# A change to a kernel

A Trainium2 kernel in raw Bass. Each change is traced through the code before it is run; then its result is given, and at the end why.

## The inputs

From the reference program:

~~~python
D_MODEL = 1024
BATCH = 1
SEQ = 512
DEPTH = 1
CONV_CH = D_MODEL
CONV_WIDTH = 31
HEAD_DIM = 64
N_Q_HEADS = 16
N_KV_HEADS = 2
GROUP = N_Q_HEADS // N_KV_HEADS
ATTN_W = N_Q_HEADS * HEAD_DIM
KV_W = N_KV_HEADS * HEAD_DIM
WINDOW = 128
BLOCK = 128
ROPE_THETA = 10000.0
PEER_HEADS = 8
N_KEYS = 128
N_EXPERTS = N_KEYS * N_KEYS
PEER_DKEY = 256
PEER_DHALF = PEER_DKEY // 2
PEER_TOPK = 16
PEER_CHUNK = 128
IN_COLS = 2 * CONV_CH + ATTN_W + 2 * KV_W + 2 * D_MODEL
EPS = 1e-6
NEG = -1e30
PLE_DIM = 256
D_FF = 2816
GLA_HEADS = 4
GLA_DK = 128
GLA_DV = 256
GLA_LOWRANK = 16
GLA_TAU = 16.0
GLA_CHUNK = 64
DSA_HEADS = 8
DSA_LATENT = 128
IDX_HEADS = 8
IDX_DIM = 64
TOPK_MAX = 256
Q_BLOCK = 128
REL_BUCKETS = 32
REL_MAX_DIST = 128
D_IN = sum(IN_SIZES)
_drawn_inputs = setup_inputs
def setup_inputs(seed=0):
    out = dict(first_inputs(seed))
    for name, value in second_inputs(seed + 1).items():
        if name != "x":
            out[name + "_2"] = value
    return out
def setup_inputs(seed=0):
    import zlib
    import numpy as np
    out = dict(_drawn_inputs(seed))
    spreads = {}
    factors = {'norm1_g': 4.358,
     'b_in': 5.183,
     'conv_b': 5.337,
     'conv_ln_g': 4.688,
     'conv_ln_b': 8.0,
     'attn_sinks': 8.0,
     'norm2_g': 5.932,
     'gla_alpha_b_2': 4.569,
     'gla_out_norm_2': 3.973,
     'ckv_norm_2': 6.699,
     'ffn2_norm_2': 3.331,
     'ple_norm_2': 6.674}
    for name, (base, spread) in spreads.items():
        noise = np.random.default_rng([zlib.crc32(name.encode()), seed]).standard_normal(out[name].shape)
        drawn = base * np.exp(spread * noise) if base else spread * noise
        out[name] = __import__('jax').numpy.asarray(drawn.astype(out[name].dtype))
    for name, factor in factors.items():
        out[name] = (out[name] * factor).astype(out[name].dtype)
    return out
~~~

## The kernel

This version passes the check below. Parts that the changes do not touch are left out, as marked.

~~~python
from contextlib import ExitStack
import numpy as np
import concourse.bass as bass
from concourse import mybir
F32 = mybir.dt.float32
BF16 = mybir.dt.bfloat16
F32R = mybir.dt.float32r
I32 = mybir.dt.int32
U32 = mybir.dt.uint32
ALU = mybir.AluOpType
ACT = mybir.ActivationFunctionType
AX = mybir.AxisListType
P = 128
S = 512
D = 1024
KT = D // P
NB = S // P
TAPS = 31
HEADS, HD = 16, 64
PH, NKEY, TOPK = 8, 128, 16
# ... lines 21 to 24 left out
GH, GDV = 4, 256
DH = 8
# ... lines 27 to 29 left out
TAKEN = -3e38
RING = 4
# ... lines 32 to 34 left out
STREAM = [
    ("glu", 16), ("q", 8), ("kv", 3), ("gates", 16), ("attn_o", 8), ("conv_out", 8), ("w_out", 8),
    ("peer_heads", 48), ("peer_u", 96), ("peer_v", 128),
    ("f1_in", 44), ("f1_out", 22),
    ("misc", 1), ("ik", 1), ("iq", 4), ("dkv", 1), ("gqk", 8), ("gv", 8), ("wide2", 32),
    ("gla_out", 8), ("dsa_out", 8), ("mix_out", 8),
    ("f2_in", 44), ("f2_out", 22), ("ple_proj", 2), ("ple_gate", 8),
]
START = {}
SLOTS = 0
# ... lines 45 to 51 stand in the diff
        for _i in range(_k):
            ORDINAL[START[_name] + _i] = len(ORDINAL)
COLS = [
    ("norm1", 8), ("b_glu", 16), ("b_q", 8), ("b_k", 2), ("b_gates", 16), ("conv_w", 8 * TAPS),
    ("conv_b", 8), ("ln_g", 8), ("ln_b", 8), ("norm2", 8), ("final1", 8), ("ffn1_n", 8),
# ... lines 57 to 65 left out
SQ = {"ident": 0, "mean": 128, "rot": 256, "iota": 384}
def tiles_of(slot):
    return slot.rearrange("p (k c) -> p k c", k=KT)
def view(ap, *dims):
    return bass.AP(tensor=ap.tensor, offset=ap.offset, ap=[ap.ap[0], *[list(d) for d in dims]])
def after(e, sem, n):
    if n > 0:
        e.wait_ge(sem, n)
def build(nc, a, out):
    ctx = ExitStack()
    def sb(c, name, shape, dt=F32):
        return c.enter_context(nc.sbuf_tensor(name, shape, dt))
    def sem(name):
        return ctx.enter_context(nc.semaphore("s_" + name))
    def sems(prefix, *names):
        return [sem(prefix + x) for x in names]
    def pair(c, shape, plain, rounded):
        with ExitStack() as here:
            x = sb(here, plain, shape, F32)
        return x, sb(c, rounded, shape, F32R)
    X = sb(ctx, "x_res", [P, KT, S])
    with ExitStack() as _a:
        H = sb(_a, "h_norm", [P, KT, S])
    with ExitStack() as _a:
        Hh = sb(_a, "h_norm_hi", [P, KT, S], F32R)
    Hl = sb(ctx, "h_low", [P, KT, S], F32R)
    ring = sb(ctx, "ring", [P, RING, D])
    cst = sb(ctx, "cst", [P, NCOLS])
    sq = sb(ctx, "squares_const", [P, 512])
    norm_sq = sb(ctx, "norm_sq", [P, 2, S])
    norm_r = sb(ctx, "norm_r", [P, S])
    root_warm = sb(ctx, "root_warm", [P, 1])
    PS = ctx.enter_context(nc.psum_tensor("ps", [P, 8, 512], F32))
    ident = sq[:, SQ["ident"]:SQ["ident"] + P]
    mean = sq[:, SQ["mean"]:SQ["mean"] + P]
    rot = sq[:, SQ["rot"]:SQ["rot"] + P]
    iota = sq[:, SQ["iota"]:SQ["iota"] + P]
    def c_(name, i=0):
        return cst[:, COL[name] + i:COL[name] + i + 1]
    arrive = [sem(f"slot{r}") for r in range(RING)]
    slot_done = sem("slot_done")
    s_hi, s_lo = sem("slot_hi"), sem("slot_lo")
# ... lines 108 to 110 left out
    n_sq, n_mm, n_root, n_inv, n_np, n_nh, n_h = sems(
# ... lines 112 to 115 left out
    def slot(e, n):
        e.wait_ge(arrive[n % RING], 16 * (n // RING + 1))
        return ring[:, n % RING, :]
    def slot_hi(e, parts, n, buffers):
        after(e, slot_done, n - buffers + 1)
        e.wait_ge(arrive[n % RING], 16 * (n // RING + 1))
        e.activation(parts[:, n % buffers, 0, :], ring[:, n % RING, :], ACT.Copy).then_inc(s_hi, 1)
    def slot_lo(e, parts, n, buffers):
        e.wait_ge(s_hi, ORDINAL[n] + 1)
        e.tensor_tensor(parts[:, n % buffers, 1, :], ring[:, n % RING, :],
                        parts[:, n % buffers, 0, :].bitcast(F32), ALU.subtract).then_inc(s_lo, 1)
# ... lines 127 to 129 left out
    def slot_tiles(e, parts, n, buffers):
        return [tiles_of(x) for x in slot_parts(e, parts, n, buffers)]
    def product3(e, psum, w2, k, x2, start, stop):
        for v, (wv, xv) in enumerate(THREE):
            mm = e.matmul(psum, w2[wv][:, k, :], x2[xv], start=start and v == 0, stop=stop and v == 2)
        return mm
    def norm_root_act(e, i, ready=None):
        e.activation(root_warm[:, :], c_("one"), ACT.Sqrt)
        for k in range(KT):
# ... lines 139 to 141 left out
            e.activation(norm_sq[:, k % 2, :], X[:, k, :], ACT.Square).then_inc(n_sq, 1)
# ... lines 143 to 161 left out
    def norm_parts_act(e, j, high, t):
        for k in range(KT):
            e.wait_ge(n_np, KT * j + k + 1)
            e.activation(high[:, k, :], t[:, k % t.shape[1], :], ACT.Copy).then_inc(n_nh, 1)
    def norm_parts_dve(e, j, gain, high, low, t, late=1):
        for k in range(KT + late):
            if k < KT:
                normed_row(e, t[:, k % t.shape[1], :], k, gain).then_inc(n_np, 1)
            if k >= late:
                m_ = k - late
                e.wait_ge(n_nh, KT * j + m_ + 1)
                e.tensor_tensor(low[:, m_, :], t[:, m_ % t.shape[1], :],
                                high[:, m_, :].bitcast(F32), ALU.subtract).then_inc(n_h, 1)
    def stream_sp(e):
        e.dma_start(cst[:, :], a["cols"]).then_inc(s_const, 16)
        e.dma_start(X[:, :, :], a["xT"].rearrange("(k p) s -> p k s", p=P)).then_inc(s_const, 16)
# ... lines 178 to 183 stand in the diff
            if 4 <= n - START["peer_heads"] < len(BEFORE_V) + 4:
                peer_sp_out(e, n - START["peer_heads"] - 4)
    m = ExitStack()
    with ExitStack() as last:
        q_hi = sb(last, "m1_merged_hi", [P, KT, S], F32R)
# ... lines 189 to 204 stand in the diff
    M = sb(m, "band_mask", [P, NB, 2 * P])
    qr = sb(m, "q_roped", [P, 2, S])
    Sb = sb(m, "scores", [P, 2, NB, 2 * P])
    pT = sb(m, "probs_T", [P, 2, 2 * NB, P])
    ra, rb = sb(m, "rope_a", [P, S]), sb(m, "rope_b", [P, S])
    osb = sb(m, "o_tokens", [P, NB, P])
    sinks = sb(m, "sinks", [P, HEADS])
    bv = sb(m, "b_v", [P, P])
# ... lines 213 to 216 left out
    m1_in, m1_pos, m1_zero, m1_ang, m1_trig = sems("m1_", "in", "positions", "zero", "angles", "trig")
    g1_gate, g1_done, q_out = sems("m1_", "glu_gate", "glu_done", "q_out")
    k_out, k_rot, k_cos, k_done, v_done = sems("m1_", "k_out", "k_rot", "k_cos", "k_done", "v_done")
# ... lines 220 to 233 stand in the diff
        for p in range(KT):
            for j in range(2):
                w2 = slot_tiles(e, w1, n_glu + 2 * p + j, 2)
                after(e, g1_done, p - 1)
# ... lines 238 to 244 stand in the diff
        for t in range(KT):
# ... lines 246 to 281 stand in the diff
                for n in range(NB):
                    mm = e.matmul(PS[:, 2 * h + n // 2, (n % 2) * 256:(n % 2) * 256 + 256],
                                  qr[:, b, n * P:(n + 1) * P], kz[:, g * 2 + h, n * P:(n + 2) * P],
# ... lines 285 to 287 left out
            for h in range(2):
                e.wait_ge(at_ex, 2 * t + h + 1)
                for c in range(2 * NB):
# ... lines 291 to 296 stand in the diff
                    for c in range(2):
# ... lines 298 to 339 stand in the diff
                    e.wait_ge(m1_merged, k + 1)
                mm = product3(e, PS[:, t % 4, :], w2, k, (q_hi[:, k, :], Q_lo[:, k, :]), k == 0,
                              k == KT - 1)
# ... lines 343 to 345 left out
    def mixer1_act(e):
        e.dma_start(rb[:, :].bitcast(I32), a["positions"].partition_broadcast(P)).then_inc(m1_pos, 16)
        e.dma_start(M[:, :, :], a["band_mask"]).then_inc(m1_in, 16)
        e.dma_start(sinks[:, :], a["sinks"].partition_broadcast(P)).then_inc(m1_in, 16)
        e.dma_start(bv[:, :], a["b_v"].partition_broadcast(P)).then_inc(m1_in, 16)
# ... lines 351 to 357 stand in the diff
        for p in range(KT):
            slot_hi(e, w1, n_glu + 2 * p + 1, 2)
            e.wait_ge(slot_done, n_glu + 2 * p + 1)
            after(e, g1_done, p - 1)
            e.activation(sig2[:, p % 2, :], PS[:, 2 * (p % 2), :], ACT.Sigmoid, bias=c_("b_glu", 2 * p))\
                .then_inc(g1_gate, 1)
            slot_hi(e, w1, n_glu + 2 * p + 2, 2)
        for t in range(KT):
            slot_hi(e, w1, n_q + t + 1, 2)
            e.wait_ge(slot_done, n_q + t + 1)
            e.activation(Q[:, t, :], PS[:, t % 4, :], ACT.Identity, bias=c_("b_q", t)).then_inc(q_out, 1)
        for j in range(2):
# ... lines 370 to 387 stand in the diff
                after(e, at_pv, 2 * t)
                bank = 0 if h else 4
# ... lines 390 to 422 stand in the diff
        e.memset(U[:, :, 0:TAPS - 1], 0.0)
        e.memset(kz[:, :, :], 0.0)
        e.memset(V[:, 0, :], 0.0).then_inc(m1_zero, 1)
        for n in range(n_g):
            slot_lo(e, w1, n, 2)
        e.wait_ge(m1_trig, 2)
# ... lines 429 to 456 stand in the diff
        e.wait_ge(m1_pos, 16)
        e.tensor_scalar(ra[:, :], rb[:, :].bitcast(I32), c_("inv_freq"), None, ALU.mult)
        for shift, dst in ((0.0, sin), (0.25, cos)):
            e.drain()
            e.tensor_scalar(dst[:, :], ra[:, :], 1.0 / TWO_PI, shift, ALU.mult, ALU.add)
            e.drain()
            e.tensor_scalar(dst[:, :], dst[:, :], MAGIC, None, ALU.add)
            e.drain()
            e.tensor_scalar(qr[:, 0, :], dst[:, :], MAGIC, None, ALU.subtract)
            e.drain()
            e.scalar_tensor_tensor(out=dst[:, :], in0=qr[:, 0, :], scalar=-6.28125, in1=ra[:, :],
                                   op0=ALU.mult, op1=ALU.add)
            for part in (-1.9350051879882812e-3, -3.01991598195675e-7):
                e.drain()
                e.scalar_tensor_tensor(out=dst[:, :], in0=qr[:, 0, :], scalar=part, in1=dst[:, :],
                                       op0=ALU.mult, op1=ALU.add)
            if shift:
                e.drain()
                e.tensor_scalar(dst[:, :], dst[:, :], TWO_PI / 4, None, ALU.add)
            e.drain()
# ... lines 477 to 501 stand in the diff
        e.wait_ge(m1_trig, 2)
        for j in range(2):
# ... lines 504 to 506 left out
            e.tensor_tensor(rb[:, :], PS[:, 4 + j, :], sin[:, :], ALU.mult)
            e.drain()
            for half in range(2):
                h = slice(64 * half, 64 * half + 64)
                e.tensor_tensor(kz[h, 2 * j + half, P:], qr[h, j, :], rb[h, :], ALU.add)\
                    .then_inc(k_done, 1)
        for g, t, b in HEAD_TILES:
            e.drain()
            e.wait_ge(at_rot, t + 1)
            e.tensor_tensor(rb[:, :], PS[:, 6, :], sin[:, :], ALU.mult)
# ... lines 517 to 522 stand in the diff
                e.scalar_tensor_tensor(
                    out=Sb[:, h, :, :].rearrange("p n k -> p (n k)"),
                    in0=PS[:, 2 * h:2 * h + 2, :].rearrange("p a b -> p (a b)"),
                    scalar=HD ** -0.5, in1=M[:, :, :].rearrange("p n k -> p (n k)"),
                    op0=ALU.mult, op1=ALU.add)
                e.drain()
                e.tensor_reduce(mx, Sb[:, h, :, :], AX.X, ALU.max)
                e.drain()
                e.tensor_scalar(nm, mx, sinks[:, 2 * t + h:2 * t + h + 1], -1.0, ALU.max, ALU.mult)
# ... lines 532 to 539 stand in the diff
                e.reciprocal(st[:, h, 5, :], st[:, h, 5, :])
                e.drain()
                e.wait_ge(at_pv, 2 * t + h + 1)
                if h == 0:
                    after(e, at_ot, t)
# ... lines 545 to 573 stand in the diff
                                   op0=ALU.mult, op1=ALU.add).then_inc(m1_added, 1)
        norm_root_dve(e, 1)
        stage_end(e, 1)
    m = ExitStack()
    p_lo = sb(m, "peer_x_lo", [P, KT, S], F32R)
    w2p = sb(m, "peer_slots", [P, 2, 2, D], F32R)
# ... lines 580 to 617 left out
    p_keys, p_ev, p_sc, p_top = sems("peer_", "keys", "evacuated", "scores", "top")
    t_gx, t_ge, t_tab, t_tt, t_tabT = sems("gate_", "shifted", "exp", "table", "turned", "table_T")
    w_hot, w_mm, w_ev = sems("w_", "one_hot", "product", "evacuated")
# ... lines 621 to 624 left out
    v_g, v_hi, v_lo, v_out, v_add = sems("v_", "gated", "gated_hi", "gated_lo", "out", "added")
# ... lines 626 to 630 left out
    TURN = UH * PH + 2
    GROUPS = S // WT
    PER = WBLK // WT
    def groups_after(j):
        first, last = TURN + 1, NKEY - 8
# ... lines 636 to 639 left out
    def peer_pe(e):
        e.wait_ge(p_keys, 16)
        for i, (kind, j) in enumerate(BEFORE_V):
# ... lines 643 to 648 left out
            w2 = slot_tiles(e, w2p, n_p + i, 2)
# ... lines 650 to 675 left out
        for j in range(NKEY):
            w2 = slot_parts(e, w2p, n_v + j, 2)
# ... lines 678 to 693 left out
    def peer_act(e):
# ... lines 695 to 698 left out
        for i, (kind, j) in enumerate(BEFORE_V):
            e.wait_ge(slot_done, n_p + i + 1)
            if kind == "q":
                after(e, p_sc, j - 1)
                e.activation(qh[:, j % 2, :], PS[:, i % 2, :], ACT.Copy).then_inc(p_ev, 1)
# ... lines 704 to 708 left out
            if kind == "u":
# ... lines 710 to 712 left out
                for g in groups_after(j):
# ... lines 714 to 717 left out
                    e.activation(view(W_out[:, b % 2, 0, g % PER * WT:], [WBLK, NKEY], [1, WT]),
                                 view(PS[:, 4 + g % 4, :], [1, NKEY], [P, WT]), ACT.Copy).then_inc(w_ev, 1)
# ... lines 720 to 725 left out
        for j in range(NKEY + 2):
            if j >= 2 and j < NKEY:
                e.wait_ge(slot_done, n_v + j - 1)
            if j < NKEY:
                e.wait_ge(v_g, j + 1)
                after(e, slot_done, n_v + j - GBUF + 1 if j >= GBUF else 0)
                e.activation(G_hi[:, j % GBUF, :], GV[:, j % GBUF, :], ACT.Copy).then_inc(v_hi, 1)
# ... lines 733 to 759 left out
    def peer_dve(e):
        norm_parts_dve(e, 1, "norm2", Hh, p_lo, p_normed)
        def top16(values, left, vals, index, n, taken=None):
# ... lines 763 to 765 left out
            for c in range(n):
                e.max_index(index[:, c, 0:8], vals[:, c, 0:8], values(c))
                ins = e.match_replace(left[:, c, :], vals[:, c, 0:8], values(c), TAKEN)
            if taken:
                ins.then_inc(taken, 1)
# ... lines 771 to 777 left out
        for h in range(PH):
            ks = slice(h * TOPK, (h + 1) * TOPK)
# ... lines 780 to 806 left out
        e.tensor_tensor(g2, g2, view(gsum[:, :], [1, NB * PH], [0, TOPK]), ALU.subtract).then_inc(t_gx, 1)
# ... lines 808 to 839 left out
        for j in range(NKEY + 1):
# ... lines 841 to 851 left out
            if j:
# ... lines 853 to 855 left out
                e.tensor_tensor(G_lo[:, i % GBUF, :], GV[:, i % GBUF, :], G_hi[:, i % GBUF, :].bitcast(F32),
                                ALU.subtract).then_inc(v_lo, 1)
        for d in range(KT):
# ... lines 859 to 862 left out
            e.tensor_tensor(X[:, d, :], PS[:, d, :], X[:, d, :], ALU.add).then_inc(v_add, 1)
# ... lines 864 to 867 left out
    f_gate, f_hidden, f_down, f_added = sems("ffn_", "gate", "hidden", "down", "added")
# ... lines 869 to 874 left out
                self.F = [sb(c, f"ffn{n}_hidden_{v}", [P, FT, S], F32R) for v in ("hi", "lo")]
# ... lines 876 to 881 left out
    def ffn_pe(e, f):
        for p in range(FT):
            for j in range(2):
                w2 = slot_tiles(e, f.parts, f.n0 + 2 * p + j, RING)
# ... lines 886 to 892 left out
        for r in range(FT):
            e.wait_ge(f.hidden, f.p0 + r + 1)
            w2 = slot_tiles(e, f.parts, f.nd + r, RING)
# ... lines 896 to 922 left out
    def ffn_dve(e, f):
# ... lines 924 to 934 left out
        for d in range(KT):
# ... lines 936 to 939 left out
            e.scalar_tensor_tensor(out=X[:, d, :], in0=PS[:, d, :], scalar=0.5, in1=X[:, d, :],
                                   op0=ALU.mult, op1=ALU.add).then_inc(f.added, 1)
# ... lines 942 to 954 left out
        att_hi = sb(last, "attended_hi", [P, KT, S], F32R)
        mg_hi = sb(last, "merged_hi", [P, KT, S], F32R)
    wide = sb(m, "wide2", [P, 32, S])
# ... lines 958 to 985 left out
    LO = [0, P, 3 * P, 6 * P, 10 * P]
    bias = sb(m, "bias_by_distance", [P, DH, S])
    qs = sb(m, "dq_static", [P, S])
    BS = sb(m, "bias_and_selection", [P, 10 * P])
    L = sb(m, "dsa_logits", [P, 10 * P])
# ... lines 991 to 999 left out
    b_mm, b_row, b_in, b_dram = sems("bias_", "product", "rows", "in", "dram")
    m2_in, m2_hd, m2_qk, m2_v, m2_decay, m2_wide = sems("m2_", "in", "evac", "qk", "v", "decay", "wide")
    c_root, c_sq, c_mm, c_nd, c_turn, c_tok = sems(
        "ckv_", "root", "square", "mean", "normed", "turned", "tokens")
    i_al, i_alo, i_ax, i_dot, i_rel, i_acc = sems(
        "ix_", "alpha", "alpha_out", "log", "dots", "relu", "sum")
    (l_b, l_d, l_e, l_q, l_k, l_s, l_p, l_el, l_kd, l_kt, l_ko, l_kv, l_st, l_o, l_or, l_on, l_ot,
     l_oo) = sems("gla_", "b", "diff", "exp", "q", "k", "scores", "picked", "el", "kd", "kdT",
                  "kd_out", "kv", "state", "o", "root", "o_norm", "oT", "o_out")
    s_bias, s_turn = sems("bias_", "tiles", "turned")
    s_silu, s_og, s_sg, s_y, s_mg, s_ad = sems(
        "m2_", "silu", "o_gated", "sigmoid", "gla_out", "merged", "added")
    (d_qs, d_bs, d_lg, d_l, d_nm, d_ex, d_nrm, d_tr, d_pt, d_pv, d_o, d_hi, d_lo) = sems(
# ... lines 1013 to 1018 left out
    def mixer2_pe(e):
# ... lines 1020 to 1041 left out
        e.matmul(PS[:, 7, :], mean, norm_sq[:, 0, :], start=True, stop=True).then_inc(c_mm, 1)
# ... lines 1043 to 1049 left out
        for x, (n, h) in enumerate(COMBOS):
            if x % 3 == 0:
                t = x // 3
                w2 = slot_tiles(e, w3, n_qk + t, 2)
# ... lines 1054 to 1068 left out
        for c in range(2):
            for kp in range(4):
                n_ = n_gv + 4 * c + kp
                w2 = [x.rearrange("p (k c) -> p k c", k=2) for x in slot_parts(e, w3, n_, 2)]
# ... lines 1073 to 1155 left out
        for t in range(KT):
            w2 = slot_tiles(e, w3b, n_do + t, 2)
# ... lines 1158 to 1164 left out
        for t in range(KT):
            w2 = slot_tiles(e, w3b, n_mo + t, 2)
# ... lines 1167 to 1176 left out
    def mixer2_act(e):
# ... lines 1178 to 1184 left out
        e.activation(gaT, PS[0:16, 0, :], ACT.Copy).then_inc(m2_hd, 1)
        e.activation(iw[:, :, :].rearrange("p n h -> p (n h)"), PS[:, 1, 0:32], ACT.Copy,
                     scale=8 ** -0.5).then_inc(m2_hd, 1)
        for j, dst in enumerate([ikT] + [iqT[:, t, :] for t in range(4)] + [ckvT[:, :]]):
            e.wait_ge(slot_done, nh + j + 2)
            e.activation(dst, PS[:, 2 + j, :], ACT.Copy).then_inc(m2_hd, 1)
        e.wait_ge(m2_hd, 8)
        e.activation(norm_sq[:, 0, :], ckvT[:, :], ACT.Square).then_inc(c_sq, 1)
        e.wait_ge(c_mm, 1)
        e.activation(norm_r[:, :], PS[:, 7, :], ACT.Sqrt, scale=float(KT), bias=c_("eps")).then_inc(c_root, 1)
        for h in range(GH):
            e.wait_ge(i_al, h + 1)
            ins = e.activation(la[:, h, :], PS[:, h, :], ACT.Identity, bias=c_("alpha_b", h))
        ins.then_inc(i_alo, 1)
        slot_hi(e, w3, n_qk, 2)
        e.wait_ge(b_mm, 1)
        for j in range(2):
            e.activation(rows_[:, j * 320:(j + 1) * 320], PS[0:DH, 4 + j, 0:320], ACT.Copy).then_inc(b_row, 1)
# ... lines 1203 to 1223 left out
        e.activation(ex, ex, ACT.Ln, bias=c_("one")).then_inc(i_ax, 1)
# ... lines 1225 to 1265 left out
        for h in range(DH):
            e.wait_ge(d_nm, h + 1)
            for n in range(NB):
                seg = L[:, LO[n]:LO[n + 1]]
                ins = e.activation(seg, seg, ACT.Exp, bias=dst_[:, 0, n:n + 1], accum_out=dst_[:, 1, n:n + 1])
# ... lines 1271 to 1284 left out
    def mixer2_pool(e):
# ... lines 1286 to 1295 left out
        def low(t):
# ... lines 1297 to 1299 left out
        for h in range(DH):
# ... lines 1301 to 1305 left out
            for n in range(NB):
                ins = e.tensor_tensor(BS[:, LO[n]:LO[n + 1]], bias[:, h, 384 - n * P:512],
# ... lines 1308 to 1315 left out
    def mixer2_dve(e):
# ... lines 1317 to 1337 left out
        for _ in range(SEL // 8):
# ... lines 1339 to 1358 left out
        for h in range(GH):
# ... lines 1360 to 1400 left out
            for n in range(1, NB - 1):
                e.drain()
                ins = e.scalar_tensor_tensor(
# ... lines 1404 to 1409 left out
            for n in range(NB):
                ins = e.tensor_scalar(ot[:, n, :], PS[:, 4 + n // 2, (n % 2) * GDV:(n % 2 + 1) * GDV],
# ... lines 1412 to 1424 left out
        for h in range(DH):
# ... lines 1426 to 1428 left out
            for n in range(NB):
                ins = e.scalar_tensor_tensor(
# ... lines 1431 to 1434 left out
            for n in range(NB):
                ins = e.tensor_reduce(dst_[:, 0, n:n + 1], L[:, LO[n]:LO[n + 1]], AX.X, ALU.max, negate=True)
# ... lines 1437 to 1441 left out
            for n in range(NB):
                seg = L[:, LO[n]:LO[n + 1]]
                ins = e.tensor_scalar(seg, seg, dst_[:, 2, n:n + 1], None, ALU.mult)
# ... lines 1445 to 1474 left out
    def ple_pe(e):
# ... lines 1476 to 1486 left out
        for t in range(KT):
            w2 = slot_tiles(e, w4, npg + t, RING)
# ... lines 1489 to 1523 left out
    with nc.Block() as block:
        @block.sync
        def _(e):
# ... lines 1527 to 1531 left out
        def _(e):
# ... lines 1533 to 1539 left out
        def _(e):
# ... lines 1541 to 1547 left out
        def _(e):
# ... lines 1549 to 1555 left out
        def _(e):
# ... lines 1557 to 1568 left out
def stream_parts(i):
    w_in = i["w_in"][0]
    val, gate, q, k, v, gates = (w_in[:, s:e] for s, e in (
# ... lines 1572 to 1575 left out
    yield "gates", tiles(gates)
# ... lines 1577 to 1584 left out
def stream_parts2(i):
# ... lines 1586 to 1590 left out
    at = np.cumsum([0, 512, 512, 1024, 1024, 16, 1024, 128, 512, 64, 8, 2048])
    gq, gk, gv, gr, ga, dq, dkv, iq, ik, iw, gates = (w[:, s:e] for s, e in zip(at[:-1], at[1:]))
    yield "misc", tiles(np.concatenate([ga, iw, np.zeros((D, P - 24), np.float32)], 1))
    yield "ik", tiles(np.concatenate([ik, ik], 1))
    yield "iq", tiles(iq)
    yield "dkv", tiles(dkv)
    yield "gqk", np.stack([tiles(gq), tiles(gk)], 1).reshape(8, P, D)
    yield "gv", gv.reshape(4, 2, P, 2, 512).transpose(3, 0, 2, 1, 4).reshape(8, P, D)
    yield "wide2", tiles(np.concatenate([gates, gr, dq], 1))
    yield "gla_out", tiles(i["gla_w_out_2"][0])
# ... lines 1601 to 1614 left out
def lay_out(i):
# ... lines 1616 to 1626 left out
    squares = np.concatenate([np.eye(P), np.full((P, P), 1.0 / D), rot,
# ... lines 1628 to 1672 left out
~~~

## The check

Each version is built for the chip and then run in the instruction-level simulator with its race detector on. The run must end, and the outputs must be finite and agree with the reference within bounds. A version can fail by a data race, a semaphore race, a deadlock, NaN or inf, wrong values, a read of memory that it has not written, or a refusal by the build. The simulator fills memory that was never written with NaN and refuses most reads of bytes that still belong to an earlier tile.

## Change 1, to the kernel above

~~~diff
--- before.py
+++ after.py
@@ -45,7 +45,7 @@
 for _name, _k in STREAM:
     START[_name] = SLOTS
     SLOTS += _k
-WHOLE = {"gates", "misc", "ik", "iq", "dkv", "wide2", "gla_out", "ple_proj"}
+WHOLE = {"misc", "ik", "iq", "dkv", "wide2", "gla_out", "ple_proj"}
 ORDINAL = {}
 for _name, _k in STREAM:
     if _name not in WHOLE:
@@ -178,6 +178,9 @@
         e.dma_start(sq[:, :], a["squares"]).then_inc(s_const, 16)
         for n in range(SLOTS):
             after(e, slot_done, n - RING + 1)
+            if n == n_co + 4:
+                e.wait_ge(m1_gated, KT)
+                e.dma_start(X[:, :, :], a["xT"].rearrange("(k p) s -> p k s", p=P)).then_inc(m1_back, 16)
             if START["peer_v"] <= n < START["f1_in"]:
                 peer_sp_back(e, n - START["peer_v"])
             e.dma_start(ring[:, n % RING, :], a["stream"][n]).then_inc(arrive[n % RING], 16)
@@ -189,16 +192,12 @@
     U = sb(m, "conv_in", [P, KT, TAPS - 1 + S])
     Y, Y_lo = pair(m, [P, KT, S], "conv_out", "conv_out_lo")
     Q, Q_lo = pair(m, [P, KT, S], "q_raw", "m1_merged_lo")
+    xl = sb(m, "m1_x_lo", [P, KT, S], F32R)
+    w1 = sb(m, "m1_slots", [P, 2, 2, D], F32R)
+    G = sb(m, "gates", [P, KT, S])
     with ExitStack() as last:
-        O_lo = sb(last, "attn_lo", [P, KT, S], F32R)
-    with ExitStack() as first:
-        xh, xl = [sb(first, "m1_x_" + v, [P, KT, S], F32R) for v in ("hi", "lo")]
-        w1 = sb(first, "m1_slots", [P, 2, 2, D], F32R)
-    O = sb(m, "attn_T", [P, KT, S])
-    G = sb(m, "gates", [P, 2 * KT, S])
-    with ExitStack() as last:
-        w1b = sb(last, "m1_last_slots", [P, 2, 2, D], F32R)
-        z_hi = sb(last, "m1_rhs_hi", [P, KT, S], F32R)
+        z_hi = sb(last, "m1_attn_hi", [P, KT, S], F32R)
+        y_hi = sb(last, "m1_conv_hi", [P, KT, S], F32R)
     kz = sb(m, "k_padded", [P, 4, P + S])
     V = sb(m, "v_tokens", [P, NB + 1, P])
     cos, sin = sb(m, "cos", [P, S]), sb(m, "sin", [P, S])
@@ -220,14 +219,27 @@
     (at_rot, at_cos, at_qr, at_sc, at_max, at_ex, at_tr, at_pt, at_pv, at_on, at_ot, at_oe,
      at_gate) = sems("at_", "rot", "qcos", "qr", "scores", "max", "exp", "trans", "probsT", "pv",
                      "norm", "oT", "o_out", "gate")
-    m1_ao, m1_gated, m1_sg, m1_zh, m1_zl, m1_merged, m1_added = sems(
-        "m1_", "attn_out", "attn_gated", "sigmoid", "rhs_hi", "rhs_lo", "merged", "added")
-    ln_in, ln_mu, ln_xc, ln_sq, ln_mm, ln_root, ln_g, ln_silu = sems(
-        "ln_", "in", "mean", "centred", "square", "var", "root", "scaled", "silu")
+    m1_gated, m1_sg, m1_zh, m1_zl, m1_sum, m1_sh, m1_merged, m1_added, m1_back = sems(
+        "m1_", "attn_gated", "sigmoid", "rhs_hi", "rhs_lo", "sum", "sum_hi", "merged", "added", "x_back")
+    ln_in, ln_mu, ln_xc, ln_sq, ln_sum, ln_mm, ln_root, ln_g, ln_silu = sems(
+        "ln_", "in", "mean", "centred", "square", "squares", "var", "root", "scaled", "silu")
     n_glu, n_q, n_kv, n_g = START["glu"], START["q"], START["kv"], START["gates"]
     n_ao, n_co, n_wo = START["attn_o"], START["conv_out"], START["w_out"]
-    EARLY = 9
     HEAD_TILES = [(t // 4, t, t % 2) for t in range(KT)]
+    BESIDE_GLU, BESIDE_Q, AFTER_ROPE, AFTER_MAX = 11, 50, 5, 10
+    def tap_order():
+        order, done = [], [0] * KT
+        def some(n, tiles_in):
+            for _ in range(n):
+                c = min(range(tiles_in), key=lambda x: done[x])
+                if done[c] < TAPS:
+                    order.append((c, done[c]))
+                    done[c] += 1
+        for p in range(KT):
+            some(BESIDE_GLU, p + 1)
+        some(KT * TAPS, KT)
+        return order
+    TAP_ORDER = tap_order()
     def mixer1_pe(e):
         e.wait_ge(s_const, CONST_IN)
         norm_root_pe(e, 0)
@@ -238,7 +250,7 @@
                 for k in range(KT):
                     if p == 0 and j == 0:
                         e.wait_ge(n_h, k + 1)
-                    mm = product3(e, PS[:, 2 * (p % 2) + j, :], w2, k, (xh[:, k, :], xl[:, k, :]),
+                    mm = product3(e, PS[:, 2 * (p % 2) + j, :], w2, k, (Hh[:, k, :], xl[:, k, :]),
                                   k == 0, k == KT - 1)
                 mm.then_inc(slot_done, 1)
         e.wait_ge(g1_done, KT)
@@ -246,36 +258,43 @@
             w2 = slot_tiles(e, w1, n_q + t, 2)
             after(e, q_out, t - 3)
             for k in range(KT):
-                mm = product3(e, PS[:, t % 4, :], w2, k, (xh[:, k, :], xl[:, k, :]), k == 0, k == KT - 1)
+                mm = product3(e, PS[:, t % 4, :], w2, k, (Hh[:, k, :], xl[:, k, :]), k == 0, k == KT - 1)
             mm.then_inc(slot_done, 1)
         e.wait_ge(q_out, KT)
         for j in range(2):
             w2 = slot_tiles(e, w1, n_kv + j, 2)
             for k in range(KT):
-                mm = product3(e, PS[:, j, :], w2, k, (xh[:, k, :], xl[:, k, :]), k == 0, k == KT - 1)
+                mm = product3(e, PS[:, j, :], w2, k, (Hh[:, k, :], xl[:, k, :]), k == 0, k == KT - 1)
             mm.then_inc(slot_done, 1)
         w2 = slot_tiles(e, w1, n_kv + 2, 2)
         for n in range(NB):
             for k in range(KT):
                 for y, (wv, xv) in enumerate(THREE):
-                    mm = e.matmul(PS[:, 2, n * P:(n + 1) * P], (xh, xl)[xv][:, k, n * P:(n + 1) * P],
+                    mm = e.matmul(PS[:, 2, n * P:(n + 1) * P], (Hh, xl)[xv][:, k, n * P:(n + 1) * P],
                                   w2[wv][:, k, :], start=k == 0 and y == 0, stop=k == KT - 1 and y == 2)
         mm.then_inc(slot_done, 1)
         for j in range(2):
             e.wait_ge(k_out, j + 1)
             e.matmul(PS[:, 4 + j, :], rot, k_raw[:, j, :], start=True, stop=True).then_inc(k_rot, 1)
-        e.wait_ge(v_done, 1)
-        e.wait_ge(k_done, 4)
         def gate_gemm(t, j):
-            w = tiles_of(slot(e, n_g + 2 * t + j))
+            w2 = slot_tiles(e, w1, n_g + 2 * t + j, 2)
             after(e, at_gate, 2 * t + j)
             for k in range(KT):
-                mm = e.matmul(PS[:, 7, :], w[:, k, :], H[:, k, :], start=k == 0, stop=k == KT - 1)
+                mm = product3(e, PS[:, 7, :], w2, k, (Hh[:, k, :], xl[:, k, :]), k == 0, k == KT - 1)
             mm.then_inc(slot_done, 1)
+        def o_turn(t):
+            e.wait_ge(at_on, 2 * t + 2)
+            for n in range(NB):
+                mm = e.transpose(PS[:, 2, n * P:(n + 1) * P], osb[:, n, :], ident)
+            mm.then_inc(at_ot, 1)
         for g, t, b in HEAD_TILES:
-            after(e, at_on, 2 * t)
+            after(e, at_on, 2 * t - 1)
             e.matmul(PS[:, 6, :], rot, Q[:, t, :], start=True, stop=True).then_inc(at_rot, 1)
             gate_gemm(t, 0)
+            if t:
+                o_turn(t - 1)
+            else:
+                e.wait_ge(k_done, 4)
             e.wait_ge(at_qr, t + 1)
             for h in range(2):
                 after(e, at_oe if h else at_pt, t if h else 2 * t)
@@ -291,6 +310,8 @@
                     mm = e.transpose(PS[:, (0 if h else 4) + c // 4, (c % 4) * P:(c % 4 + 1) * P],
                                      Sb[:, h, c // 2, (c % 2) * P:(c % 2 + 1) * P], ident)
                 mm.then_inc(at_tr, 1)
+            if t == 0:
+                e.wait_ge(v_done, 1)
             for h in range(2):
                 e.wait_ge(at_pt, 2 * t + h + 1)
                 for n in range(NB):
@@ -298,42 +319,42 @@
                         mm = e.matmul(PS[:, 3 if h else 6, n * HD:(n + 1) * HD], pT[:, h, 2 * n + c, :],
                                       V[:, n + c, g * HD:(g + 1) * HD], start=c == 0, stop=c == 1)
                 mm.then_inc(at_pv, 1)
-            e.wait_ge(at_on, 2 * t + 2)
-            for n in range(NB):
-                mm = e.transpose(PS[:, 2, n * P:(n + 1) * P], osb[:, n, :], ident)
-            mm.then_inc(at_ot, 1)
-        e.wait_ge(at_gate, 2 * KT)
-        e.wait_ge(at_oe, KT)
-        for t in range(KT):
-            w2 = slot_tiles(e, w1b, n_ao + t, 2)
-            after(e, m1_ao, t - 3)
-            for k in range(KT):
+        def attn_out(t, ks):
+            w2 = slot_tiles(e, w1, n_ao + t, 2)
+            for k in ks:
                 if t == 0:
                     e.wait_ge(m1_zl, k + 1)
-                mm = product3(e, PS[:, t % 4, :], w2, k, (z_hi[:, k, :], O_lo[:, k, :]), k == 0,
+                mm = product3(e, PS[:, t % 4, :], w2, k, (z_hi[:, k, :], Q_lo[:, k, :]), k == 0,
                               k == KT - 1)
-            mm.then_inc(slot_done, 1)
-        e.wait_ge(ln_in, 1)
-        for c in range(KT):
-            mm = e.matmul(PS[:, 5, :], mean, Y[:, c, :], start=c == 0, stop=c == KT - 1)
-        mm.then_inc(ln_mu, 1)
-        for c in range(KT):
-            e.wait_ge(ln_sq, c + 1)
-            e.matmul(PS[:, 6, :], mean, norm_sq[:, c % 2, :], start=c == 0, stop=c == KT - 1)\
-                .then_inc(ln_mm, 1)
-        e.wait_ge(m1_ao, KT)
-        for t in range(KT):
-            w2 = slot_tiles(e, w1b, n_co + t, 2)
+            if k == KT - 1:
+                mm.then_inc(slot_done, 1)
+        attn_out(0, range(KT - 1))
+        o_turn(KT - 1)
+        attn_out(1, range(KT - 1))
+        attn_out(0, range(KT - 1, KT))
+        attn_out(1, range(KT - 1, KT))
+        e.wait_ge(at_oe, KT)
+        for t in range(2, KT):
+            after(e, m1_gated, t - 3)
+            attn_out(t, range(KT))
+            if t == 2:
+                e.wait_ge(ln_in, 1)
+                e.matmul(PS[:, 5, :], mean, ra[:, :], start=True, stop=True).then_inc(ln_mu, 1)
+            if t == 5:
+                e.wait_ge(ln_sum, 1)
+                e.matmul(PS[:, 6, :], mean, rb[:, :], start=True, stop=True).then_inc(ln_mm, 1)
+        e.wait_ge(m1_gated, KT)
+        for t in range(KT):
+            w2 = slot_tiles(e, w1, n_co + t, 2)
             after(e, m1_merged, t - 3)
             for k in range(KT):
                 if t == 0:
                     e.wait_ge(m1_zl, KT + k + 1)
-                mm = product3(e, PS[:, t % 4, :], w2, k, (z_hi[:, k, :], Y_lo[:, k, :]), k == 0,
+                mm = product3(e, PS[:, t % 4, :], w2, k, (y_hi[:, k, :], Y_lo[:, k, :]), k == 0,
                               k == KT - 1)
             mm.then_inc(slot_done, 1)
         for t in range(KT):
-            w2 = slot_tiles(e, w1b, n_wo + t, 2)
-            e.wait_ge(m1_merged, min(t + 5, KT))
+            w2 = slot_tiles(e, w1, n_wo + t, 2)
             after(e, m1_added, t - 3)
             for k in range(KT):
                 if t == 0:
@@ -351,7 +372,7 @@
         e.wait_ge(s_const, CONST_IN)
         norm_root_act(e, 0)
         slot_hi(e, w1, 0, 2)
-        norm_parts_act(e, 0, xh, H)
+        norm_parts_act(e, 0, Hh, Y)
         for n, dst in enumerate((sin, cos)):
             e.wait_ge(m1_ang, n + 1)
             e.activation(dst[:, :], dst[:, :], ACT.Sin).then_inc(m1_trig, 1)
@@ -370,18 +391,31 @@
             slot_hi(e, w1, n_kv + j + 1, 2)
             e.wait_ge(slot_done, n_kv + j + 1)
             e.activation(k_raw[:, j, :], PS[:, j, :], ACT.Identity, bias=c_("b_k", j)).then_inc(k_out, 1)
+        slot_hi(e, w1, n_g + 1, 2)
         def gate(t, j):
             e.wait_ge(slot_done, n_g + 2 * t + j + 1)
-            e.activation(G[:, 2 * t + j, :], PS[:, 7, :], ACT.Identity, bias=c_("b_gates", 2 * t + j))\
-                .then_inc(at_gate, 1)
+            i = 2 * t + j
+            e.activation(G[:, i, :] if i < KT else X[:, i - KT, :], PS[:, 7, :], ACT.Identity,
+                         bias=c_("b_gates", i)).then_inc(at_gate, 1)
+            slot_hi(e, w1, n_g + i + 2, 2)
+        def attended(t):
+            e.wait_ge(at_ot, t + 1)
+            e.activation(Q[:, t, :], PS[:, 2, :], ACT.Copy).then_inc(at_oe, 1)
+        def attended_hi(t):
+            e.wait_ge(at_oe, t + 1)
+            e.activation(z_hi[:, t, :], Q[:, t, :], ACT.Copy).then_inc(m1_zh, 1)
         for g, t, b in HEAD_TILES:
             gate(t, 0)
+            if t:
+                attended(t - 1)
             for h in range(2):
                 e.wait_ge(at_max, 2 * t + h + 1)
                 for n in range(NB):
                     e.activation(Sb[:, h, n, :], Sb[:, h, n, :], ACT.Exp, bias=st[:, h, 1, n:n + 1],
                                  accum_out=st[:, h, 3, n:n + 1])
                 e.activation(st[:, h, 4, :], st[:, h, 2, :], ACT.Exp).then_inc(at_ex, 1)
+            if t:
+                attended_hi(t - 1)
             gate(t, 1)
             for h in range(2):
                 e.wait_ge(at_tr, 2 * t + h + 1)
@@ -390,33 +424,40 @@
                 e.activation(pT[:, h, :, :].rearrange("p c k -> p (c k)"),
                              PS[:, bank:bank + 2, :].rearrange("p a b -> p (a b)"), ACT.Copy)\
                     .then_inc(at_pt, 1)
-            e.wait_ge(at_ot, t + 1)
-            e.activation(O[:, t, :], PS[:, 2, :], ACT.Copy).then_inc(at_oe, 1)
-        e.drain()
-        slot_hi(e, w1b, n_ao, 2)
-        for t in range(KT):
-            e.activation(z_hi[:, t, :], O[:, t, :], ACT.Copy).then_inc(m1_zh, 1)
-        slot_hi(e, w1b, n_ao + 1, 2)
-        for t in range(2 * KT):
+        attended(KT - 1)
+        attended_hi(KT - 1)
+        e.wait_ge(at_gate, 2 * KT)
+        for t in range(KT):
+            e.activation(X[:, t, :], X[:, t, :], ACT.Sigmoid).then_inc(m1_sg, 1)
+        for n in range(2, 4):
+            slot_hi(e, w1, n_ao + n, 2)
+        for t in range(KT):
             e.activation(G[:, t, :], G[:, t, :], ACT.Sigmoid).then_inc(m1_sg, 1)
-        for t in range(KT):
-            if t:
-                slot_hi(e, w1b, n_ao + t + 1, 2)
-            e.wait_ge(slot_done, n_ao + t + 1)
-            e.activation(H[:, t, :], PS[:, t % 4, :], ACT.Copy).then_inc(m1_ao, 1)
+        slot_hi(e, w1, n_ao + 4, 2)
         for c in range(KT):
             e.wait_ge(ln_xc, c + 1)
-            after(e, ln_mm, c - 1)
+            after(e, ln_sum, c - 1)
             e.activation(norm_sq[:, c % 2, :], Y[:, c, :], ACT.Square).then_inc(ln_sq, 1)
-        e.wait_ge(ln_mm, KT)
+            if c == 3:
+                slot_hi(e, w1, n_ao + 5, 2)
+        slot_hi(e, w1, n_ao + 6, 2)
+        e.wait_ge(ln_mm, 1)
         e.activation(ra[:, :], PS[:, 6, :], ACT.Sqrt, bias=c_("eps")).then_inc(ln_root, 1)
+        slot_hi(e, w1, n_ao + 7, 2)
         for c in range(KT):
             e.wait_ge(ln_g, c + 1)
             e.activation(Y[:, c, :], Y[:, c, :], ACT.Silu, bias=c_("ln_b", c)).then_inc(ln_silu, 1)
             e.wait_ge(ln_silu, c + 1)
-            e.activation(z_hi[:, c, :], Y[:, c, :], ACT.Copy).then_inc(m1_zh, 1)
-        for n in range(n_co + 1, n_wo + KT):
-            slot_hi(e, w1b, n, 2)
+            e.activation(y_hi[:, c, :], Y[:, c, :], ACT.Copy).then_inc(m1_zh, 1)
+            if c == 3:
+                slot_hi(e, w1, n_co, 2)
+        slot_hi(e, w1, n_co + 1, 2)
+        for t in range(KT):
+            slot_hi(e, w1, n_co + t + 2, 2)
+            e.wait_ge(m1_sum, t + 1)
+            e.activation(q_hi[:, t, :], Q[:, t, :], ACT.Copy).then_inc(m1_sh, 1)
+        for n in range(n_wo + 2, n_wo + KT):
+            slot_hi(e, w1, n, 2)
         norm_root_act(e, 1, (m1_added, 0))
         stage_end(e, 1)
     def mixer1_pool(e):
@@ -429,28 +470,27 @@
         for j in range(2):
             e.wait_ge(k_out, j + 1)
             e.tensor_tensor(qr[:, j, :], k_raw[:, j, :], cos[:, :], ALU.mult).then_inc(k_cos, 1)
-        e.wait_ge(k_done, 4)
-        for t in range(KT):
+        slot_lo(e, w1, n_g, 2)
+        def cosine(t):
             after(e, at_qr, t)
             e.tensor_tensor(ra[:, :], Q[:, t, :], cos[:, :], ALU.mult).then_inc(at_cos, 1)
-        def rest(t, src, low, n):
-            e.wait_ge(m1_zh, n + t + 1)
-            e.tensor_tensor(low[:, t, :], src[:, t, :], z_hi[:, t, :].bitcast(F32), ALU.subtract)\
+        def attended_lo(t):
+            e.wait_ge(m1_zh, t + 1)
+            e.tensor_tensor(Q_lo[:, t, :], Q[:, t, :], z_hi[:, t, :].bitcast(F32), ALU.subtract)\
                 .then_inc(m1_zl, 1)
-        slot_lo(e, w1b, n_ao, 2)
-        for t in range(KT):
-            rest(t, O, O_lo, 0)
-        slot_lo(e, w1b, n_ao + 1, 2)
-        e.wait_ge(m1_sg, 2 * KT)
-        for t in range(KT):
+        e.wait_ge(k_done, 4)
+        cosine(0)
+        slot_lo(e, w1, n_g + 1, 2)
+        for t in range(KT):
+            if t + 1 < KT:
+                cosine(t + 1)
+            slot_lo(e, w1, n_g + 2 * t + 2, 2)
             if t:
-                slot_lo(e, w1b, n_ao + t + 1, 2)
-            e.wait_ge(m1_ao, t + 1)
-            e.tensor_tensor(H[:, t, :], H[:, t, :], G[:, t + KT, :], ALU.mult).then_inc(m1_gated, 1)
-        for t in range(KT):
-            rest(t, Y, Y_lo, KT)
-        for n in range(n_co + 1, n_wo + KT):
-            slot_lo(e, w1b, n, 2)
+                attended_lo(t - 1)
+            slot_lo(e, w1, n_g + 2 * t + 3, 2)
+        attended_lo(KT - 1)
+        for n in range(n_ao + 2, n_wo + KT):
+            slot_lo(e, w1, n, 2)
         stage_end(e, 1)
     def mixer1_dve(e):
         e.wait_ge(s_const, CONST_IN)
@@ -477,25 +517,33 @@
             e.tensor_scalar(dst[:, :], dst[:, :], 3.1415925, -3.1415925, ALU.min, ALU.max)\
                 .then_inc(m1_ang, 1)
         norm_root_dve(e, 0)
-        norm_parts_dve(e, 0, "norm1", xh, xl, H)
+        norm_parts_dve(e, 0, "norm1", Hh, xl, Y)
         e.wait_ge(m1_in, 48)
         e.wait_ge(m1_zero, 1)
+        at = 0
+        def taps(at, n):
+            fresh = set()
+            for c, w in TAP_ORDER[at:at + n]:
+                if c in fresh or at == 0 or not fresh:
+                    e.drain()
+                    fresh = set()
+                fresh.add(c)
+                if w == 0:
+                    e.tensor_scalar(Y[:, c, :], U[:, c, 0:S], c_("conv_w", c), c_("conv_b", c), ALU.mult,
+                                    ALU.add)
+                else:
+                    e.scalar_tensor_tensor(out=Y[:, c, :], in0=U[:, c, w:w + S],
+                                           scalar=c_("conv_w", w * KT + c), in1=Y[:, c, :],
+                                           op0=ALU.mult, op1=ALU.add)
+            return at + n
         for p in range(KT):
             e.wait_ge(slot_done, n_glu + 2 * p + 2)
             e.wait_ge(g1_gate, p + 1)
             e.scalar_tensor_tensor(out=U[:, p, TAPS - 1:], in0=PS[:, 2 * (p % 2) + 1, :],
                                    scalar=c_("b_glu", 2 * p + 1), in1=sig2[:, p % 2, :], op0=ALU.add,
                                    op1=ALU.mult).then_inc(g1_done, 1)
-        def tap(w):
-            e.drain()
-            for c in range(KT):
-                e.scalar_tensor_tensor(out=Y[:, c, :], in0=U[:, c, w:w + S], scalar=c_("conv_w", w * KT + c),
-                                       in1=Y[:, c, :], op0=ALU.mult, op1=ALU.add)
-        e.drain()
-        for c in range(KT):
-            e.tensor_scalar(Y[:, c, :], U[:, c, 0:S], c_("conv_w", c), c_("conv_b", c), ALU.mult, ALU.add)
-        for w in range(1, 1 + EARLY):
-            tap(w)
+            at = taps(at, BESIDE_GLU)
+        at = taps(at, BESIDE_Q)
         e.wait_ge(slot_done, n_kv + 3)
         e.tensor_tensor(V[:, 1:, :], PS[:, 2, :].rearrange("p (n c) -> p n c", n=NB),
                         view(bv[:, :], [0, NB], [1, P]), ALU.add).then_inc(v_done, 1)
@@ -517,6 +565,7 @@
             e.drain()
             e.wait_ge(at_cos, t + 1)
             e.tensor_tensor(qr[:, b, :], ra[:, :], rb[:, :], ALU.add).then_inc(at_qr, 1)
+            at = taps(at, AFTER_ROPE)
             for h in range(2):
                 e.wait_ge(at_sc, 2 * t + h + 1)
                 mx, nm, ds = st[:, h, 0, :], st[:, h, 1, :], st[:, h, 2, :]
@@ -532,8 +581,9 @@
                 e.drain()
                 e.tensor_scalar(ds, nm, sinks[:, 2 * t + h:2 * t + h + 1], None, ALU.add)\
                     .then_inc(at_max, 1)
+            at = taps(at, AFTER_MAX)
             for h in range(2):
-                tap(2 * t + h + 1 + EARLY)
+                e.drain()
                 e.wait_ge(at_ex, 2 * t + h + 1)
                 e.tensor_tensor(st[:, h, 5, :], st[:, h, 3, :], st[:, h, 4, :], ALU.add)
                 e.drain()
@@ -545,29 +595,62 @@
                 e.tensor_tensor(osb[:, :, h * HD:(h + 1) * HD],
                                 PS[:, 3 if h else 6, 0:NB * HD].rearrange("p (n c) -> p n c", n=NB),
                                 view(st[:, h, 5, :], [1, NB], [0, HD]), ALU.mult).then_inc(at_on, 1)
-        for w in range(2 * KT + 1 + EARLY, TAPS):
-            tap(w)
-        e.drain().then_inc(ln_in, 1)
+        taps(at, len(TAP_ORDER) - at)
+        e.drain()
+        e.tensor_tensor(ra[:, :], Y[:, 0, :], Y[:, 1, :], ALU.add)
+        for c in range(2, KT):
+            e.drain()
+            ins = e.tensor_tensor(ra[:, :], ra[:, :], Y[:, c, :], ALU.add)
+        ins.then_inc(ln_in, 1)
+        def gate_attended(t):
+            e.wait_ge(slot_done, n_ao + t + 1)
+            e.wait_ge(m1_sg, t + 1)
+            e.tensor_tensor(H[:, t, :], PS[:, t % 4, :], X[:, t, :], ALU.mult).then_inc(m1_gated, 1)
+        def square_sum(c):
+            e.wait_ge(ln_sq, c + 1)
+            if c:
+                e.drain()
+                return e.tensor_tensor(rb[:, :], rb[:, :], norm_sq[:, c % 2, :], ALU.add)
+            return e.tensor_copy(rb[:, :], norm_sq[:, 0, :])
+        gate_attended(0)
+        gate_attended(1)
         e.wait_ge(ln_mu, 1)
         for c in range(KT):
             e.tensor_tensor(Y[:, c, :], Y[:, c, :], PS[:, 5, :], ALU.subtract).then_inc(ln_xc, 1)
+            if c == 3:
+                gate_attended(2)
+            if c:
+                square_sum(c - 1).then_inc(ln_sum, 1)
+        square_sum(KT - 1).then_inc(ln_sum, 1)
+        for t in range(3, 6):
+            gate_attended(t)
         e.wait_ge(ln_root, 1)
         e.reciprocal(ra[:, :], ra[:, :])
-        e.drain()
+        gate_attended(6)
+        e.drain()
+        def conv_lo(c):
+            e.wait_ge(m1_zh, KT + c + 1)
+            e.tensor_tensor(Y_lo[:, c, :], Y[:, c, :], y_hi[:, c, :].bitcast(F32), ALU.subtract)\
+                .then_inc(m1_zl, 1)
         for c in range(KT):
             e.scalar_tensor_tensor(out=Y[:, c, :], in0=Y[:, c, :], scalar=c_("ln_g", c), in1=ra[:, :],
                                    op0=ALU.mult, op1=ALU.mult).then_inc(ln_g, 1)
+            if c >= 2:
+                conv_lo(c - 2)
+            if c == 3:
+                gate_attended(7)
+        for c in range(KT - 2, KT):
+            conv_lo(c)
+        e.wait_ge(m1_sg, 2 * KT)
         for t in range(KT):
             e.wait_ge(slot_done, n_co + t + 1)
             e.tensor_tensor(G[:, t, :], PS[:, t % 4, :], G[:, t, :], ALU.mult)
             e.drain()
-            e.wait_ge(m1_gated, t + 1)
-            e.tensor_tensor(Q[:, t, :], G[:, t, :], H[:, t, :], ALU.add)
-            e.drain()
-            e.tensor_copy(q_hi[:, t, :], Q[:, t, :])
-            e.drain()
+            e.tensor_tensor(Q[:, t, :], G[:, t, :], H[:, t, :], ALU.add).then_inc(m1_sum, 1)
+            e.wait_ge(m1_sh, t + 1)
             e.tensor_tensor(Q_lo[:, t, :], Q[:, t, :], q_hi[:, t, :].bitcast(F32), ALU.subtract)\
                 .then_inc(m1_merged, 1)
+        e.wait_ge(m1_back, 16)
         for t in range(KT):
             e.wait_ge(slot_done, n_wo + t + 1)
             e.scalar_tensor_tensor(out=X[:, t, :], in0=PS[:, t % 4, :], scalar=1.0, in1=X[:, t, :],
~~~

### Trace

1. Hunks in order.
- `WHOLE` loses "gates", so gate slots get `ORDINAL` entries and the hi/lo split.
- SP reloads `X` at `n_co + 4` after `m1_gated`.
- Allocation: `xl`, `w1`, `G` become permanent; `z_hi`, `y_hi` sit in a closed `last` directly before `kz`.
- New semaphores `m1_sum`, `m1_sh`, `m1_back`, `ln_sum`; `tap_order` replaces `EARLY`.
- PE: `Hh` for `xh`, gate GEMM becomes `product3` over `w1`, `o_turn` is delayed, `attn_out` is split by k, layer-norm sums use one matmul each in banks 5 and 6.
- ACT: `slot_hi` calls among the gates, gates 8 to 15 into `X`, `attended`, `attended_hi`, later sigmoids, `y_hi`, `q_hi`.
- Pool: `slot_lo` and `cosine` interleaved, `attended_lo`, all later lows.
- DVE: taps reordered, sums in `ra` and `rb`, `gate_attended`, `conv_lo`, merged split.

2. Numbering. The stream gives glu 0 to 15, q 16 to 23, kv 24 to 26, gates 27 to 42, attn_o 43 to 50, conv_out 51 to 58, w_out 59 to 66. So `n_g` = 27, `n_ao` = 43, `n_co` = 51, `n_wo` = 59. With gates out of `WHOLE`, `ORDINAL[n]` = n for all of these.

3. Does the new `X` traffic clash? Gates with i ≥ 8 write `X[:, i - KT, :]` from t = 4 on, long after the norm has read `X`. The sigmoid rewrites it on ACT and `gate_attended` reads it after `m1_sg`. SP waits for `m1_gated` 8 before reloading; DVE waits `m1_back` 16 before adding. Slot 55's ring load sits behind that wait, but `m1_gated` 8 needs only slots up to 50. The wait itself closes.

4. Which slots does ACT split? Before the loops, `slot_hi(e, w1, 0, 2)`. The glu loop issues 2p+1 and 2p+2: 1, 2, up to 16. The q loop issues `n_q + t + 1`: 17 to 24. The kv loop issues `n_kv + j + 1`: j = 0 gives 25, j = 1 gives 26. Then comes the added `slot_hi(e, w1, n_g + 1, 2)`, slot 28. Inside `gate`, `slot_hi(e, w1, n_g + i + 2, 2)` gives 29 for i = 0, 36 for i = 7, 44 for i = 15. Then 45 and 46, 47, 48, 49, 50, 51, 52, 53 to 60, and 61 to 66. Slot 27 is absent. These hunks of `mixer1_act` are contiguous, so no left-out line there can hold it.

5. What does Pool do with slot 27? `slot_lo(e, w1, n_g, 2)` waits `s_hi` ≥ 28. Slots 0 to 26 make 27 increments. The 28th is slot 28's, whose `after(e, slot_done, 27)` is met once slot 26 is done, and which waits on `arrive[0]`. Pool then passes and reads `ring[:, 3, :]` and `w1[:, 1, 0, :]`. The latter still holds the high part of slot 25. The former is slot 27's DMA destination.

6. Is that read of `ring[:, 3, :]` ordered behind its DMA? `slot_lo` has no wait on `arrive`; it relies on the `slot_hi` of the same slot having waited on `arrive[n % RING]`. For slot 27 that would be `arrive[3]` ≥ 112, and no ACT instruction waits for it. ACT's slot 28 waits on `arrive[0]`, a later DMA of the same issuing engine. The Trainium skill's DMA page says completion is not FIFO per issuing engine and that only the full 16 means all data landed. Pool's other waits before that read, `m1_trig` and `k_out`, trace back to no slot after 26. No wait on slot 27's own arrival orders the DMA write with Pool's read. If nothing else orders the two, this is a data race on SBUF. `slot_parts` is left out, but a wait there is on PE and comes after Pool's increment, so it cannot order Pool.

7. How does the shifted count go on? From here the increment of `slot_hi(n)` brings `s_hi` to n, while `slot_lo(n)` waits for n+1. Slot 28's low waits for slot 29's high, which follows `gate(0, 0)` on `slot_done` 28, so the gates progress. For slots 28 and later, the next slot's high is later on ACT, so the arrival of slot n is covered.

8. Does the lag stop somewhere? PE order at the end is `attn_out(0, range(KT - 1))`, `o_turn(7)`, `attn_out(1, range(KT - 1))`, and only then `attn_out(0, range(KT - 1, KT))`, which increments `slot_done` to 44. `attn_out(1)` needs the parts of slot 44, so Pool's `slot_lo` of 44, which needs `s_hi` ≥ 45. That is slot 45's high, behind `after(e, slot_done, 44)`. PE waits for Pool, Pool for ACT, ACT for PE. This assumes `slot_parts` waits on the low part, which the pattern `s_lo` requires; that line is left out. Even without this cycle, slot 66's low would wait for `s_hi` 67, while `norm_root_act` for the next stage needs `m1_added`. A hang follows if the run gets that far.

9. Does `z_hi` overlay live data? The closed `last` returns its bytes, as `H` and `Hh` show, so `z_hi` starts where `kz` starts. `z_hi[:, 0, :]` covers 2048 bytes, equal to `kz[:, 0, 0:512]`. `attended_hi(0)` runs on ACT at t = 1, after `at_max` 4. PE at t = 2 still reads `kz[:, 0, ...]`, since g = 0 until t = 3. Is this a race? PE waits `at_pt` 4, raised by later ACT work, and ScalarE is strict FIFO, so the write is ordered before the read. The scores of head 4 then use attention values as keys. It is wrong data, but later than the slot-27 read.

10. Remaining places. `q_hi` overlays `U` only after the taps finish, since `m1_sum` follows them in DVE order. `H` overlays `Hh`; `gate_attended(0)` waits slot 43, after the last gate GEMM. `osb` for t+1 is written only after `at_ot` t+1 through the h == 0 `after(e, at_ot, t)`. `ra` is handed from Pool to DVE through `at_cos`. These close.

11. Weighing. Three faults stand. First in time is Pool's read of slot 27's ring bytes with no wait on that slot's arrival, which, if unordered, a detector of unordered accesses sees on every schedule. Second is the overwritten `kz`, third the hang around slot 44. If the detector only objects to accesses that overlap in time, slot 27 would probably have landed already and the hang would be what shows. The forecast is a failure by data race, with deadlock the nearest alternative.

Verdict before the run: it fails with a data race (chance of passing: 2 in 100).

### Result

The version read memory that it had not written, or went out of bounds.

~~~text
RuntimeError: Attempt to read data for sbuf tensor k_padded (id: 27) accessed memory that's potentially conflicting with
  - m1_attn_hi (line 77, 
~~~

## Trying a fix

Step 9 found it: `m1_attn_hi` is `z_hi`, written over `k_padded` (`kz`, id 27) while scores need it; the message is cut at line 77. Its writes must wait for `at_pv` 16. Step 4's missing slot 27 and the short `ln_sum` wait are mended too.

~~~diff
--- before.py
+++ after.py
@@ -342,5 +342,5 @@
                 e.matmul(PS[:, 5, :], mean, ra[:, :], start=True, stop=True).then_inc(ln_mu, 1)
             if t == 5:
-                e.wait_ge(ln_sum, 1)
+                e.wait_ge(ln_sum, KT)
                 e.matmul(PS[:, 6, :], mean, rb[:, :], start=True, stop=True).then_inc(ln_mm, 1)
         e.wait_ge(m1_gated, KT)
@@ -392,4 +392,5 @@
             e.wait_ge(slot_done, n_kv + j + 1)
             e.activation(k_raw[:, j, :], PS[:, j, :], ACT.Identity, bias=c_("b_k", j)).then_inc(k_out, 1)
+        slot_hi(e, w1, n_g, 2)
         slot_hi(e, w1, n_g + 1, 2)
         def gate(t, j):
@@ -415,6 +416,4 @@
                                  accum_out=st[:, h, 3, n:n + 1])
                 e.activation(st[:, h, 4, :], st[:, h, 2, :], ACT.Exp).then_inc(at_ex, 1)
-            if t:
-                attended_hi(t - 1)
             gate(t, 1)
             for h in range(2):
@@ -425,4 +424,7 @@
                              PS[:, bank:bank + 2, :].rearrange("p a b -> p (a b)"), ACT.Copy)\
                     .then_inc(at_pt, 1)
+        e.wait_ge(at_pv, 2 * KT)
+        for t in range(KT - 1):
+            attended_hi(t)
         attended(KT - 1)
         attended_hi(KT - 1)
@@ -486,8 +488,7 @@
                 cosine(t + 1)
             slot_lo(e, w1, n_g + 2 * t + 2, 2)
-            if t:
-                attended_lo(t - 1)
             slot_lo(e, w1, n_g + 2 * t + 3, 2)
-        attended_lo(KT - 1)
+        for t in range(KT):
+            attended_lo(t)
         for n in range(n_ao + 2, n_wo + KT):
             slot_lo(e, w1, n, 2)
~~~

After `at_pv` 16 no engine reads `kz`, `V`, `cos` or `sin`. Rows 0 to 6 of `z_hi` come before `attended(KT - 1)`, so PE can reach `o_turn(KT - 1)`. Slot 27 restores the `s_hi` count, and PE takes `rb` only after all eight sums. No space is added. The main risk is a further fault in the rewritten overlap, or one resting on left-out lines. Chance of passing: 77 in 100.

The patched version passed the check.

The run confirms that the patched version passes; it was not run on a chip. The patch cures the overlay and gives up the overlap of the `z_hi` copies and their low parts with the head loop. "Its writes must wait for `at_pv` 16" is too strong: rows 0 and 1 cover only keys last read at t = 3, and another placement would do. The slot 27 and `ln_sum` hunks were not run alone.

## Why change 1 failed

The check refuses most reads of bytes that now belong to another tile, and closing an ExitStack gives the bytes to the next one. Before the change `w1b` lay over `kz`, and `z_hi` began 16384 bytes further on, over the end of `sin` and the tiles after it; ACT wrote both only after the head loop, behind `at_ot` 8. On a chip the keys in `kz[:, 0, :]` would be overwritten at t = 1, before head 4 reads them at t = 2.

The trace in hindsight. Step 9 found the cause but called it "wrong data, but later than the slot-27 read", though the check says such a read is refused. Step 11 assumed that a detector "sees on every schedule" the read of slot 27. The run got as far as the `k_padded` read without such a report; why the detector said nothing first is not shown. Its fallback, that without that report the hang would be what shows, is false as well: the `kz` read at t = 2 comes before slot 44 and is refused first. A small slip is in step 1: `G` does not become permanent, since it already was in `m`; it only shrinks from 2 * KT rows to KT.

The missing high part of slot 27 is a real fault, as steps 4 to 6 counted. The patched version adds `slot_hi(e, w1, n_g, 2)`, which also ends the shifted count behind step 8's cycle at slot 44. That cycle was not run.

Step 10's "These close" left out another place: PE waited `e.wait_ge(ln_sum, 1)` before reading `rb`, while `square_sum` writes `rb` eight times, one copy and seven adds, each counted in `ln_sum`. The patched version waits for `KT`. No run showed that fault by itself.

To carry over. When a buffer is placed over another by closing an ExitStack, compare, for the bytes that they share, the last read of the tile used first with the first write of the tile used later. The write must be ordered after that read; here it came before, and the check refused the read instead of only yielding a wrong value.
